# A change to a kernel

A Trainium2 kernel in raw Bass. Each change is traced through the code before it is run; then its result is given, and at the end why.

## The inputs

From the reference program:

~~~python
D_MODEL = 1024
BATCH = 1
SEQ = 128
DEPTH = 2
DEC_BATCH = 1
DEC_SEQ = 512
PAST_LEN = 128
GRID_W = 64
HEAD_DIM = 64
N_HEADS = D_MODEL // HEAD_DIM
H_RET = N_HEADS // 2
H_NA = N_HEADS - H_RET
RET_DK = HEAD_DIM
RET_DV = HEAD_DIM
RET_CHUNK = 128
WIN_R = 8
WIN_C = 16
NA_QB = 16
NA_KBW = NA_QB + WIN_C
NA_NCB = GRID_W // NA_QB
MLA_HEADS = N_HEADS
MLA_Q_LORA = 384
MLA_KV_LORA = 256
MLA_NOPE = 64
MLA_ROPE = 32
MLA_V = 64
MLA_SCALE = (MLA_NOPE + MLA_ROPE) ** -0.5
ROPE_BASE = 10000.0
D_FF = 4 * D_MODEL
Q_BLOCK = 128
N_A_LAYERS = (DEPTH + 1) // 2
N_C_LAYERS = DEPTH // 2
EPS = 1e-6
NEG_INF = -1e30
AC_IN = 2 * H_RET * RET_DK + 2 * H_RET * RET_DV + 3 * H_NA * HEAD_DIM
AC_OUT = H_RET * RET_DV + H_NA * HEAD_DIM
C_IN = MLA_Q_LORA + MLA_KV_LORA + MLA_ROPE
kernel_name = 'hybrid_retention_na_mla_flow_step'
~~~

The reference program's inputs, by name, type and shape:

~~~text
x_prompt: float32 [1, 128, 1024]
x_sample: float32 [1, 512, 1024]
state_ret_fwd: float32 [1, 1, 8, 64, 64]
state_ret_bwd: float32 [1, 1, 8, 64, 64]
cache_na_k: float32 [1, 1, 8, 128, 64]
cache_na_v: float32 [1, 1, 8, 128, 64]
cache_mla_ckv: float32 [1, 1, 128, 256]
cache_mla_kpe: float32 [1, 1, 128, 32]
c: float32 [1, 1024]
c_ctx: float32 [1024]
w_ada: float32 [2, 1024, 6144]
b_ada: float32 [2, 6144]
norm_gains: float32 [2, 4, 1024]
w_mlp_in: float32 [2, 1024, 4096]
w_mlp_out: float32 [2, 4096, 1024]
w_in_ac: float32 [1, 1024, 3584]
w_out_ac: float32 [1, 1024, 1024]
ret_decay_fwd: float32 [1, 8]
ret_decay_bwd: float32 [1, 8]
na_rpb: float32 [1, 8, 15, 31]
w_in_c: float32 [1, 1024, 672]
mla_q_norm: float32 [1, 384]
mla_kv_norm: float32 [1, 256]
w_uq: float32 [1, 384, 1536]
w_uk: float32 [1, 256, 1024]
w_uv: float32 [1, 256, 1024]
w_out_c: float32 [1, 1024, 1024]
~~~

## The kernel

This version passes the check below. Parts that the changes do not touch are left out, as marked.

~~~python
from contextlib import ExitStack
import concourse.bass as bass
from concourse import mybir
F32 = mybir.dt.float32
F32R = mybir.dt.float32r
ALU = mybir.AluOpType
ACT = mybir.ActivationFunctionType
AX = mybir.AxisListType
P = 128
D = 1024
KD = D // P
TL, TC = 512, 128
T = TL + TC
NP = 128
HALF = T // 2
ROWS, GRID_W = 8, 64
BLK = P // ROWS
NB = TL // P
# ... lines 19 to 22 left out
NKEY = KW * ROWS
RPB_R, RPB_C = 15, 31
KQ, KKV = 3, 2
ROPE = 32
DFF = 4096
CH = 8
NCH = DFF // (CH * P)
EPS = 1e-6
MLA_SCALE = 96 ** -0.5
LN2 = 0.6931471805599453
LOWEST = -3.0e38
STAGE = 4
PIECE = 1024
SHIFT1, SCALE1, GATE1, SHIFT2, SCALE2, GATE2 = range(6)
A1, G1, A2, G2 = range(4)
ROW_GAIN, ROW_C, ROW_CTX, ROW_QN, ROW_KVN, VROWS = 0, 64, 72, 80, 83, 85
# ... lines 39 to 57 stand in the diff
    out, at = {}, 0
    for row in table:
        out[row[0]] = at
        at += row[1]
# ... lines 62 to 66 left out
    for _, n, who in UNITS:
# ... lines 68 to 72 left out
def unit_tile(name, u):
    n = TILES[name]
    if KIND[name] in ("half0", "half1"):
# ... lines 76 to 94 stand in the diff
NORM_AT = first_of(NORMS)
NORM_NO = {name: n for n, (name, _) in enumerate(NORMS)}
NORM_K = dict(NORMS)
# ... lines 98 to 103 stand in the diff
PAIRS = NH // 2
N_NA = PAIRS * (NB + 1)
MLA_PAIRS = NH_MLA // 2
# ... lines 107 to 112 left out
ADA_RING = 3
# ... lines 114 to 117 left out
OPS = 2 * KD
IN_C = (3, 4, 5, 0, 1, 2)
GROUPS = tuple((0, j) for j in range(4, 12)) + tuple((1, j) for j in range(12))
G_AC, G_MLP0, G_ALL = 6, 18, 20
ACC = 3
HALVES = (((0, HALF, 0),), ((HALF, TL, 0), (TL, T, 1)))
V_BANKS = (0, 4, 5, 6, 7)
BIAS_W = ROWS * RPB_C + 24
GATE_AT = (12, 14, 16, 18)
# ... lines 127 to 140 stand in the diff
            for step, later in (("sum", 1), ("copy", 2), ("turn", 3), ("columns", 5)):
                steps[step, *units[at + later]] = (n + count) // (2 * OPS) - 1
        n += count
# ... lines 144 to 146 left out
def build(nc, i, o):
    top = ExitStack()
    with top:
# ... lines 150 to 153 left out
        def lay(offset, *rows):
            with ExitStack() as s:
                if offset:
                    sb(f"pad{len(pads)}", [P, offset * 256], stack=s)
                    pads.append(offset)
                return [sb(name, shape, dt, s) for name, shape, dt in rows]
# ... lines 160 to 165 left out
        def pair(g, rows=slice(0, P)):
            b = first_bank(g)
            return ps[rows, b:b + 2, 0:HALF]
        def single(g, rows=slice(0, P)):
            return ps[rows, first_bank(g), 0:HALF]
        def half(s):
            return slice(HALF * s, HALF * (s + 1))
        def two(ap):
            return ap.rearrange("p (n c) -> p n c", n=2)
# ... lines 175 to 191 left out
        stage = sb("stage", [P, STAGE, PIECE])
        w_hi = sb("w_hi", [P, 2, PIECE], F32R)
        w_lo = sb("w_lo", [P, 2, PIECE], F32R)
# ... lines 195 to 201 left out
        oT, kn, nv, state, fin, kd, rvc, kT, gate, rv = lay(
# ... lines 203 to 219 left out
        [dback] = lay(127, ("dback", [P, 1024], F32))
        [nkt] = lay(134, ("nkt", [P, NH, HD], F32))
        s32 = [sq[:, 0, 0:384], sq[:, 1, 0:384], nt[:, 0, 0:384], nt[:, 1, 0:384]]
# ... lines 223 to 237 stand in the diff
        peak_ctx, ident_r = w_lo[:, side[0], 752:864], w_lo[:, side[0], 896:1024]
        part_a = [nt[:, 1, 0:TL], rstd[:, 0:TL]]
# ... lines 240 to 246 stand in the diff
        decay_in, dist_in = sem("decay_in"), sem("dist_in")
        w_in = [sem(f"w_in{n}") for n in range(STAGE)]
# ... lines 249 to 251 left out
        w_hi_done, w_lo_done = sem("w_hi_done"), sem("w_lo_done")
        unit_done, act_evac, dve_evac = sem("unit_done"), sem("act_evac"), sem("dve_evac")
# ... lines 254 to 257 left out
        ada_acc, ada_red, row_out, row_t = [sem(n) for n in ("ada_acc", "ada_red", "row_out", "row_t")]
# ... lines 259 to 263 left out
        v_done, v_out = sem("v_done"), sem("v_out")
# ... lines 265 to 278 left out
        pc_t, pc_out, tok_t, tok_out, kmas_done, km_rope, qrope_done, vm_done, vm_out, km_zero = [
# ... lines 280 to 292 left out
            def link(self, instruction):
                self.n += 1
                instruction.then_inc(self.sem, 1)
                self.engine.wait_ge(self.sem, self.at + self.n)
# ... lines 297 to 340 left out
        def piece_width(n):
            for name, k in PIECES:
                if PIECE_AT[name] <= n < PIECE_AT[name] + k:
                    if name == "in_c" and IN_C[piece_tile(name, n - PIECE_AT[name])] == 5:
# ... lines 345 to 383 stand in the diff
                .then_inc(ada_in[n % ADA_RING], 16)
        def slab_place(m):
            return (slab_ac if m < SLABS * G_AC else slab_mlp)[:, m % 2]
# ... lines 387 to 400 left out
        def _(sp):
            def load_piece(name, j):
                n = PIECE_AT[name] + j
                src = piece_source(name, j)
                if n >= STAGE:
                    sp.wait_ge(w_lo_done, n - STAGE + 1)
                dst = stage[:, n % STAGE, 0:piece_width(n)].rearrange("p (k m) -> p k m", k=src.shape[1])
                sp.dma_start(dst, src).then_inc(w_in[n % STAGE], 16)
# ... lines 409 to 411 left out
            def load_slab(m):
                layer, group = GROUPS[m // SLABS]
                if m >= 2:
                    sp.wait_ge(ada_acc, SLAB_K * 2 * (m - 1))
# ... lines 416 to 419 left out
            def load_mlp(layer):
                ops, _ = ADA[layer]
                for name, _ in mlp_stages(layer):
                    for j in range(dict(PIECES)[name]):
                        load_piece(name, j)
# ... lines 425 to 432 stand in the diff
                at = rpb[:, ROWS - 1:ROWS, 0:1]
                src = bass.AP(at.tensor, at.offset, [[RPB_R * RPB_C, NH], [-RPB_C, ROWS], [1, ROWS * RPB_C]])
# ... lines 435 to 519 left out
            for a, b in ((0, 4), (4, 7), (7, 8)):
                sp.wait_ge(y_out, b)
                cols = slice(P * a, P * b)
                sp.dma_start(o["y_sample"][0, :, cols].rearrange("(b p) d -> p b d", p=P), ytok[:, 0:NB, cols])\
                    .then_inc(stored, 16)
                sp.dma_start(o["y_prompt"][0, :, cols], ytok[:, NB, cols]).then_inc(stored, 16)
            sp.wait_ge(stored, 16 * 12)
        @block.tensor
        def _(pe):
            mm = nc.tensor.matmul
            def free_pair(g):
# ... lines 531 to 533 left out
                if g >= back:
                    a, d = EVAC[g - back]
                    if a:
                        pe.wait_ge(act_evac, a)
                    if d:
                        pe.wait_ge(dve_evac, d)
            def unit(name, u, k_tiles, m, x_hi, x_lo, ready=None, base=0, wide=None, beside=None):
                wide = wide or m
# ... lines 542 to 549 stand in the diff
                    if ready:
                        ready(k, j)
                    for s in range(2) if only is None else (only,):
                        out = ps[0:m, first_bank(g) + (s if only is None else 0), 0:HALF]
# ... lines 554 to 557 left out
                last.then_inc(unit_done, 1)
            def sum_squares(name, s):
                at, n, out = NORM_AT[name], NORM_K[name], sums_at(name, s)
                pe.wait_ge(sq_done[s], at + 1)
                if n > 2:
                    pe.wait_ge(added[s], ADD_AT[name] + n - 2)
                for b, tokens in enumerate(blocks(s)):
                    mm(out[:, b:b + 1], rstd[:, tokens], ones[:, 0:1], start=b == 0, stop=False)
                pe.wait_ge(sq_done[s], at + n)
                for b, tokens in enumerate(blocks(s)):
                    last = mm(out[:, b:b + 1], sq[:, (n - 1) % 2, tokens], ones[:, 0:1], start=False, stop=b == 2)
                last.then_inc(sums_done[s], 1)
            def spread_root(name, s):
                no, out = NORM_NO[name], spread(name, s)
                pe.wait_ge(rs_ready[s], no + 1)
                for b, (a, c) in enumerate(((0, 0), (P, 0), (2 * P, HALF - 2 * P))):
                    w = min(P, HALF - a)
                    last = mm(out[:, a:a + w], rs[:, no % 2, 3 * s + b:3 * s + b + 1].to_broadcast([P, P]),
                              ident[:, P - w:P], start=True, stop=True)
                last.then_inc(rstd_done[s], 1)
# ... lines 578 to 647 left out
            for j in range(20):
# ... lines 649 to 651 left out
                if j == 19:
                    pe.wait_ge(act_evac, EVAC[18][0])
# ... lines 654 to 656 left out
            for part in range(2):
                for j in range(4):
                    n = PIECE_AT["rv"] + 4 * part + j
                    pe.wait_ge(w_lo_done, n + 1)
                    for b in range(5):
                        if part and j == 0:
                            pe.wait_ge(v_out, b + 1)
# ... lines 664 to 670 stand in the diff
                            last = mm(out, xh, wh, start=False, stop=k == KD - 1)
                        if part == 0 and j == 1 and b == 0:
                            turn_rows(2, 1)
                    last.then_inc(v_done, 1)
# ... lines 675 to 813 left out
            for t in range(N_NA + 3):
# ... lines 815 to 817 left out
                    na_turn(t - 2)
                if t >= 3:
# ... lines 820 to 827 stand in the diff
                    pe.wait_ge(o_lo_done, KD + k + 1 if layer else j + 1)
                x_hi, x_lo = (o_hi, o_lo) if layer else (h2_hi, h2_lo)
                for u in range(16):
                    unit(name, u, KD, P, x_hi, x_lo, ready=ready if u == 0 else None,
                         beside=sums_beside(f"y{layer}a", f"in{layer}m", 0, 5, u - 8))
            def mlp(layer):
                y_name, x_name = f"y{layer}a", f"in{layer}m"
                base = 40 * layer
                for name, c in mlp_stages(layer):
                    s = unit_tile(name, 0)[1] if c == 0 else None
                    for u in range(16 if c == NCH - 1 and name[0] == "d" else 8):
                        at = u + 8 * (name[0] == "d")
# ... lines 840 to 842 left out
                        else:
                            def ready(k, j):
                                pe.wait_ge(h2_lo_done, base + k + 1)
                            after = sums_beside(y_name, x_name, 1, 9, at) if s == 0 else None
                            if c == NCH - 1 and layer == 0:
                                after = sums_beside("y0m", "in1", 0, 5, u - 8)
                            elif c == NCH - 1 and u == 8:
                                after = {4: lambda: sum_squares("y1m", 0)}
                            elif c == NCH - 1 and u == 9:
                                after = {0: lambda: spread_root("y1m", 0)}
# ... lines 853 to 856 left out
            def ada_beside(layer, name, u):
                _, steps = ADA[layer]
# ... lines 859 to 876 left out
                j, s = unit_tile("in_c", u)
# ... lines 878 to 883 left out
            for h in range(NH_MLA):
# ... lines 885 to 890 left out
                if h == 6:
                    pe.wait_ge(cn_lo, 2 * KQ + KKV)
# ... lines 893 to 896 left out
            g0, n0 = UNIT_AT["uk"], PIECE_AT["uk"]
            for m in range(8):
                g, n = g0 + m, n0 + m // 4
                pe.wait_ge(w_lo_done, n + 1)
# ... lines 901 to 907 stand in the diff
                        mm(out, wl, xh, start=k == 0, stop=False)
                        mm(out, wh, xl, start=False, stop=False)
                        last = mm(out, wh, xh, start=False, stop=k == KKV - 1)
                last.then_inc(unit_done, 1)
            pe.wait_ge(act_evac, EVAC[UNIT_AT["uk"] + 7][0])
# ... lines 913 to 922 left out
            def rough_scores(p, e, b):
# ... lines 924 to 929 left out
                mm(ps[:, 1, 0:NP], q, k_hi[e][:, TL:T], start=True, stop=True).then_inc(a_s, 1)
            for j in range(12):
                s, b = j // 6, j % 6
                n = PIECE_AT["uv"] + s
                pe.wait_ge(w_lo_done, n + 1)
# ... lines 935 to 941 stand in the diff
                    mm(out, xl, wh, start=False, stop=False)
                    last = mm(out, xh, wh, start=False, stop=k == KKV - 1)
                last.then_inc(vm_done, 1)
# ... lines 945 to 1074 left out
        def _(act):
            chain = Chain(act, "act_chain")
            f = nc.scalar.activation
            def square(name, s, k, src):
# ... lines 1079 to 1084 left out
                f(dst, src, ACT.Square).then_inc(sq_done[s], 1)
            def square_root(name, s, features):
                no = NORM_NO[name]
                act.wait_ge(sums_done[s], no + 1)
                if no >= 2:
                    act.wait_ge(rstd_done[s], no - 1)
                f(rs[:, no % 2, 3 * s:3 * s + 3], sums_at(name, s), ACT.Sqrt, scale=1.0 / features, bias=eps[:])\
                    .then_inc(root_done[s], 1)
            def operand(name, s, k, out):
                act.wait_ge(h_full[s], KD * MOD_NO[name] + k + 1)
                f(out[:, k, half(s)], norm_place(name, s, k), ACT.Copy).then_inc(h_hi_done[s], 1)
            def y_square(name, stage, u):
                j, s = unit_tile(stage, u)
                act.wait_ge(dve_evac, EVAC[UNIT_AT[stage] + u][1])
                square(name, s, u % 8, yT[:, j, half(s)])
# ... lines 1100 to 1112 stand in the diff
                for n in split_after(UNIT_AT[name] + u):
                    act_split(act, n)
            def mod_rows(n):
# ... lines 1116 to 1118 left out
                f(modrow_a[:, n % 2, :], ps[0:2, n % 2, 0:ADA_W], ACT.Copy).then_inc(modrow_done, 1)
# ... lines 1120 to 1138 left out
            def row_copy(p, bank):
                act.wait_ge(ada_red, p + 1)
# ... lines 1141 to 1221 left out
            def na_copy(t, e):
# ... lines 1223 to 1226 left out
                f(pTA[:, 2 * (t % 2) + e, 0:w], ps[:, 4 + e, 0:w], ACT.Copy).then_inc(na_pt, 1)
            def head_pair_high(k):
# ... lines 1229 to 1232 left out
                f(h2_hi[:, k, :], oT[:, k, :], ACT.Copy).then_inc(o_hi_done, 1)
# ... lines 1234 to 1243 left out
            def up(name, u, v):
                g, (j, s) = UNIT_AT[name] + u, unit_tile(name, u)
                cols = slice(0, T) if s is None else half(s)
                act.wait_ge(unit_done, g + 1)
                if v >= 2:
                    act.wait_ge(h2_lo_done, v - 1)
                if s is None:
                    f(two(r32[:, v % 2, :]), pair(g), ACT.Relu).then_inc(act_evac, 1)
# ... lines 1252 to 1267 stand in the diff
                    row_copy(steps["copy", name, u], 6)
            def mlp(layer):
                y_name, x_name, v = f"y{layer}a", f"in{layer}m", 40 * layer
                for name, c in mlp_stages(layer):
                    early = c == 0 and unit_tile(name, 0)[1] == 0
                    for u in range(16 if c == NCH - 1 and name[0] == "d" else 8):
# ... lines 1274 to 1293 stand in the diff
            def past_copies():
                act.wait_ge(pc_t, 1)
                for k in range(KKV):
                    f(ckn[:, k, TL:TL + NP], ps[:, 6, P * k:P * (k + 1)], ACT.Copy)
                act.wait_ge(km_zero, 3)
                f(kmas[64:96, TL:TL + NP], ps[0:ROPE, 7, 0:P], ACT.Copy).then_inc(pc_out, 1)
            for u in range(12):
# ... lines 1301 to 1314 stand in the diff
                    square_root("cq", 0, KQ * P)
                if u in (9, 11):
                    s_ = u // 11
                    for k in range(KQ):
                        act.wait_ge(cn_full, KQ * s_ + k + 1)
                        f(cq_hi[:, k, half(s_)], nt[:, k % 2, half(s_)], ACT.Copy).then_inc(cn_hi, 1)
                if u == 9:
                    square_root("cq", 1, KQ * P)
                split("in_c", u)
# ... lines 1324 to 1329 stand in the diff
                elif u >= 10:
                    act.wait_ge(act_evac, EVAC[g][0])
# ... lines 1332 to 1337 left out
            act.wait_ge(act_evac, EVAC[UNIT_AT["in_c"] + 11][0])
            f(kmas[64:96, TL + NP:T + NP], cT[0:ROPE, 5, TL:T], ACT.Copy).then_inc(km_rope, 1)
            for h in range(NH_MLA):
                g = UNIT_AT["uq"] + h
                split("uq", h)
                act.wait_ge(unit_done, g + 1)
                if h == 0:
                    act.wait_ge(cn_lo, 2 * KQ)
                f(two(qm[96:P, h, :]), pair(g, slice(64, 96)), ACT.Copy, scale=MLA_SCALE).then_inc(q_plain, 1)
                f(two(qm[0:64, h, :]), pair(g, slice(0, 64)), ACT.Copy, scale=MLA_SCALE).then_inc(act_evac, 1)
                if h == 1:
                    act.wait_ge(pc_out, 1)
                    for k in range(KKV):
                        act.wait_ge(cn_full, 2 * KQ + k + 1)
                        f(ck_hi[:, k, :], ckn[:, k, :], ACT.Copy).then_inc(cn_hi, 1)
                if h == 7:
                    act.wait_ge(tok_t, 1)
                    f(tokc[:, 0:256], ps[:, 6, 0:256], ACT.Copy)
                    f(tokc[:, 256:288], ps[:, 7, 0:ROPE], ACT.Copy).then_inc(tok_out, 1)
# ... lines 1357 to 1432 left out
            for p in range(MLA_PAIRS):
                for i in range(10):
# ... lines 1435 to 1443 left out
                    if p == MLA_PAIRS - 1 and i == 3:
                        act.wait_ge(r_t, NH_MLA)
                        for n in range(2):
                            act_split(act, PIECE_AT["out1"] + n)
# ... lines 1448 to 1454 stand in the diff
                src = ps[:, 2 * (k % 2):2 * (k % 2) + 2, :].rearrange("p n c -> p (n c)")[:, 0:T]
                f(ytok[:, :, P * k:P * (k + 1)], src.rearrange("p (b f) -> p b f", b=5), ACT.Copy).then_inc(y_out, 1)
        @block.vector
        def _(dve):
            chain = Chain(dve, "dve_chain")
            link = chain.link
            tt, ts, stt = nc.vector.tensor_tensor, nc.vector.tensor_scalar, nc.vector.scalar_tensor_tensor
            def root(name, s):
                no = NORM_NO[name]
                dve.wait_ge(root_done[s], no + 1)
                nc.vector.reciprocal(rs[:, no % 2, 3 * s:3 * s + 3], rs[:, no % 2, 3 * s:3 * s + 3])\
                    .then_inc(rs_ready[s], 1)
            def residual(name, layer, which, r, s, k):
                first, cols = KD * r, half(s)
# ... lines 1469 to 1477 left out
            def modulate(name, layer, which, shift, s, k):
                cols = half(s)
# ... lines 1480 to 1715 left out
            def na_rowmin(t, e):
# ... lines 1717 to 1721 left out
                add = bm[:, n % 2, e, :] if b < NB else bm[:, 0, 0, NKEY:NKEY + NP]
                if t >= 2:
                    dve.wait_ge(na_e, 2 * (t - 2) + e + 1)
                nc.vector.tensor_tensor_reduce(s32[2 * (t % 2) + e][:, 0:w], ps[:, 2 * (t % 2) + e, 0:w], add, -1.0,
                                               -LOWEST, ALU.add, ALU.min, smA[:, 0, x:x + 1]).then_inc(na_max, 1)
            def na_norm(t, e):
# ... lines 1728 to 1730 left out
                ts(pA[:, x, 0:w], pA[:, x, 0:w], smA[:, 2, x:x + 1], None, ALU.mult).then_inc(na_p, 1)
# ... lines 1732 to 1738 left out
            for m in range(PAIRS):
                dve.wait_ge(gn_mm, m + 1)
                b = 4 + 2 * (m % 2)
                tt(two(oT[:, m, :]), two(oT[:, m, :]), ps[:, b:b + 2, 0:HALF], ALU.mult).then_inc(gn_done, 1)
# ... lines 1743 to 1749 left out
                if t >= 4:
                    na_store(t - 4)
# ... lines 1752 to 1775 stand in the diff
                v = 40 * layer
                ops, steps = ADA[layer]
                for name, c in mlp_stages(layer):
                    early = c == 0 and unit_tile(name, 0)[1] == 0
                    for u in range(16 if c == NCH - 1 and name[0] == "d" else 8):
                        if early and name[0] == "u" and u == 0:
                            for k in (6, 7):
# ... lines 1783 to 1820 stand in the diff
            def query_full(s, k):
                dve.wait_ge(rstd_done[s], NORM_NO["cq"] + 1)
# ... lines 1823 to 1831 left out
            for u in range(12):
                if u == 0:
                    for k in (6, 7):
                        modulate("in1", 1, A1, SHIFT1, 0, k)
                if u == 6:
# ... lines 1837 to 1843 stand in the diff
                    query_low(0, 0)
                    query_full(0, 2)
# ... lines 1846 to 2034 left out
            def norm_beside(x_name, s, at, residuals, tiles):
                for k in residuals.get(at, ()):
                    add_square(x_name, s, k)
                for k in tiles.get(at, ()):
                    low_part(x_name, s, k, hM_hi, hM_lo)
# ... lines 2040 to 2051 left out
            sweeps("y0m", "in1")
# ... lines 2053 to 2155 left out
    rope = np.concatenate([cos, sin, cos * MLA_SCALE, sin * MLA_SCALE]).astype(np.float32)
# ... lines 2157 to 2179 left out
~~~

## The check

Each version is built for the chip and then run in the instruction-level simulator with its race detector on. The run must end, and the outputs must be finite and agree with the reference within bounds. A version can fail by a data race, a semaphore race, a deadlock, NaN or inf, wrong values, a read of memory that it has not written, or a refusal by the build. The simulator fills memory that was never written with NaN and refuses most reads of bytes that still belong to an earlier tile.

## Change 1, to the kernel above

~~~diff
--- before.py
+++ after.py
@@ -39,19 +39,21 @@
 NORMS = (("in0", KD), ("y0a", KD), ("in0m", KD), ("y0m", KD), ("in1", KD), ("cq", KQ), ("ckv", KKV),
          ("y1a", KD), ("in1m", KD), ("y1m", KD))
 STAGES = (("ac", 20, "units", "a"), ("rv", 4, "values", ""), ("nv", 4, "values", ""), ("out0", 8, "sweeps", "a"),
-          ("up00", 8, "half0", "a"), ("down00", 8, "half0", "d"), ("up00b", 8, "half1", "a"),
-          ("down00b", 8, "half1", "d"), ("up01", 8, "units", "a"),
+          ("up00", 8, "half0", "a"), ("down00", 8, "half0", "a"), ("up00b", 8, "half1", "a"),
+          ("down00b", 8, "half1", "a"), ("up01", 8, "units", "a"),
           ("down01", 8, "units", "d"), ("up02", 8, "units", "a"), ("down02", 8, "units", "d"),
           ("up03", 8, "units", "a"), ("down03", 8, "sweeps", "d"),
           ("in_c", 6, "sweeps", "a"), ("uq", 8, "heads", "ad"), ("uk", 2, "keys", "a"), ("uv", 2, "values", ""),
           ("out1", 8, "sweeps", "a"),
-          ("up10", 8, "half0", "a"), ("down10", 8, "half0", "d"), ("up10b", 8, "half1", "a"),
-          ("down10b", 8, "half1", "d"), ("up11", 8, "units", "a"),
+          ("up10", 8, "half0", "a"), ("down10", 8, "half0", "a"), ("up10b", 8, "half1", "a"),
+          ("down10b", 8, "half1", "a"), ("up11", 8, "units", "a"),
           ("down11", 8, "units", "d"), ("up12", 8, "units", "a"), ("down12", 8, "units", "d"),
           ("up13", 8, "units", "a"), ("down13", 8, "sweeps", "d"))
 TILES = {name: n for name, n, _, _ in STAGES}
 KIND = {name: kind for name, _, kind, _ in STAGES}
-PIECES = tuple((name, 2 * n - 2 if kind == "sweeps" else n) for name, n, kind, _ in STAGES)
+KEEP = 5
+SECOND = {8: (3, 4, 5, 6, 7, 2, 1, 0), 6: (3, 4, 5, 2, 1, 0)}
+PIECES = tuple((name, 2 * n - KEEP if kind == "sweeps" else n) for name, n, kind, _ in STAGES)
 UNITS = tuple((name, {"units": n, "half0": n, "half1": n, "sweeps": 2 * n, "heads": 2 * n, "keys": 4 * n, "values": 0}[kind], who)
               for name, n, kind, who in STAGES)
 def first_of(table):
@@ -76,19 +78,50 @@
         return u, int(KIND[name][4])
     if KIND[name] != "sweeps":
         return u, None
-    if u < n:
-        return u, 0
-    return (n - 2 + u - n if u < n + 2 else 2 * n - 1 - u), 1
+    return (u, 0) if u < n else (SECOND[n][u - n], 1)
 def unit_piece(name, u):
     n = TILES[name]
     if KIND[name] == "heads":
         return u // 2
     if KIND[name] == "keys":
         return u // 4
-    return u if KIND[name] == "units" or u < n else u - 2
+    if u < n:
+        return u
+    tile = SECOND[n][u - n]
+    return tile if tile >= n - KEEP else u - KEEP
 def piece_tile(name, q):
     n = TILES[name]
-    return q if q < n else 2 * n - 3 - q
+    return q if q < n else SECOND[n][q + KEEP - n]
+def piece_used(n):
+    name = [x for x, k in PIECES if PIECE_AT[x] <= n][-1]
+    j = n - PIECE_AT[name]
+    if KIND[name] == "values":
+        return name, j
+    return "unit", max(UNIT_AT[name] + u for u in range(dict((x, k) for x, k, _ in UNITS)[name])
+                       if unit_piece(name, u) == j)
+def split_plan():
+    slots, before, after = [], [], []
+    free, last = {}, -1
+    for name, k in PIECES:
+        for j in range(k):
+            n = PIECE_AT[name] + j
+            wide = name in WIDE and (j >= 2 or name not in ENTRY)
+            allowed = range(2 + EXTRA * wide)
+            slot = min(allowed, key=lambda s: free.get(s, (-1, None)))
+            prior = free.get(slot, (-1, None))[1]
+            used, g = piece_used(n)
+            order = g if used == "unit" else UNIT_AT[name] - 1 + n / 1000
+            slots.append(slot)
+            before.append(prior)
+            at = -1
+            if prior is not None and piece_used(prior)[0] == "unit":
+                at = piece_used(prior)[1]
+            if name in ENTRY and j >= 2:
+                at = max(at, UNIT_AT[name] + (j - 1) // 2)
+            last = max(last, at)
+            after.append(last)
+            free[slot] = (order, n)
+    return slots, before, after
 def mlp_stages(layer):
     out = [(f"{part}{layer}0{late}", 0) for late in ("", "b") for part in ("up", "down")]
     return out + [(f"{part}{layer}{c}", c) for c in range(1, NCH) for part in ("up", "down")]
@@ -98,6 +131,11 @@
 ADD_AT = {name: sum(k - 2 for _, k in NORMS[:n]) for n, (name, _) in enumerate(NORMS)}
 PIECE_AT = first_of(PIECES)
 UNIT_AT = first_of(UNITS)
+EXTRA = 3
+WIDE = ("out0", "up00", "down00", "down03", "in_c", "out1", "up10", "down10", "down13")
+ENTRY = ("out0", "down03", "out1", "down13")
+SLOT, BEFORE, SPLIT_AFTER = split_plan()
+BY_HAND = tuple(range(PIECE_AT["out0"] + 2)) + (PIECE_AT["out1"], PIECE_AT["out1"] + 1)
 EVAC = evacuations()
 ADA = {}
 MOD_NO = {"in0": 0, "in0m": 1, "in1": 2, "in1m": 3}
@@ -127,14 +165,14 @@
 RES8, MOD8 = {1: (0, 1), 2: (2, 3), 3: (4, 5), 4: (6, 7)}, {6: (0, 1, 2), 7: (3, 4, 5)}
 RES6, MOD6 = {1: (0, 1, 2), 2: (3, 4, 5), 3: (6, 7)}, {5: (0, 1, 2)}
 RES16 = {n + 1: (n,) for n in range(KD)}
-MOD16 = {10: (0,), 11: (1, 2), 12: (3,), 13: (4, 5), 14: (6,), 15: (7,)}
+MOD16 = {11: (0,), 12: (1, 2), 13: (3, 4), 14: (5,), 15: (6, 7)}
 def ada_plan(layer):
     n, end = OPS * (G_AC if layer == 0 else G_MLP0), OPS * (G_MLP0 if layer == 0 else G_ALL)
     units = [(name, u) for name, c in mlp_stages(layer) for u in range(16 if c == NCH - 1 and name[0] == "d" else 8)]
-    rate = {f"up{layer}0": 0, f"down{layer}0": 0, f"up{layer}0b": 1, f"down{layer}0b": 2}
+    rate = {f"up{layer}0": 0, f"down{layer}0": 0, f"up{layer}0b": 0, f"down{layer}0b": 2}
     ops, steps = {}, {}
     for at, (name, u) in enumerate(units):
-        count = min(rate.get(name, 4 + (name[0] == "d")), end - n)
+        count = min(rate.get(name, 4 + 2 * (name[0] == "d")), end - n)
         if count:
             ops[name, u] = (n, count)
         if n // (2 * OPS) < (n + count) // (2 * OPS):
@@ -223,15 +261,17 @@
         hM_hi, hM_lo, r32, s2, h2_hi, h2_lo, yT = lay(
             0, ("hM_hi", [P, KD, T], F32R), ("hM_lo", [P, KD, T], F32R), ("r32", [P, 2, T], F32), ("s2", [P, 2, T], F32),
             ("h2_hi", [P, CH, T], F32R), ("h2_lo", [P, CH, T], F32R), ("yT", [P, KD, T], F32))
-        qm, km, vm, ck_hi, ck_lo, rope, kmas, ckn = lay(
+        qm, km, vm, ck_hi, ck_lo = lay(
             0, ("qm", [P, NH_MLA, T], F32), ("km", [P, NH_MLA, T + NP], F32), ("vm", [P, 6, D], F32),
-            ("ck_hi", [P, KKV, T + NP], F32R), ("ck_lo", [P, KKV, T + NP], F32R), ("rope", [P, T], F32),
-            ("kmas", [P, T + NP], F32), ("ckn", [P, KKV, T + NP], F32))
+            ("ck_hi", [P, KKV, T + NP], F32R), ("ck_lo", [P, KKV, T + NP], F32R))
+        rope, ckn = lay(68, ("rope", [P, T], F32), ("ckn", [P, KKV, T + NP], F32))
+        [kmas] = lay(134, ("kmas", [P, T + NP], F32))
         [cT] = lay(40, ("cT", [P, 6, T], F32))
         pastc, tokc, rt = lay(60, ("pastc", [P, 288], F32), ("tokc", [P, 288], F32), ("rt", [P, 2, T], F32))
         cq_hi, cq_lo = lay(88, ("cq_hi", [P, KQ, T], F32R), ("cq_lo", [P, KQ, T], F32R))
+        wx_hi, wx_lo = lay(110, ("wx_hi", [P, EXTRA, PIECE], F32R), ("wx_lo", [P, EXTRA, PIECE], F32R))
         pT, qB = lay(112, ("pT", [P, P_RING, TL], F32), ("qB", [P, 2, 2, TL], F32))
-        side = [(PIECE_AT["uv"] + e) % 2 for e in range(2)]
+        side = [SLOT[PIECE_AT["uv"] + e] for e in range(2)]
         k_hi = [w_hi[:, side[e], 0:T] for e in range(2)]
         q_hi = [w_lo[:, side[e], 0:TL] for e in range(2)]
         peak = [w_lo[:, side[e], T:T + 104] for e in range(2)]
@@ -240,7 +280,7 @@
         part_b = [sq[:, 0, 0:TL], sq[:, 1, 0:TL]]
         inv = nt[:, 0, 0:TL]
         [o8] = lay(40, ("o8", [P, KD, 2 * (T + NP)], F32R))
-        [xN] = lay(110, ("xN", [P, KD, T], F32))
+        [xN] = lay(20, ("xN", [P, KD, T], F32))
         [ytok] = lay(0, ("ytok", [P, 5, D], F32))
         const_in, rows_in, x_in = sem("const_in"), sem("rows_in"), sem("x_in")
         ada_in = [sem(f"ada_in{n}") for n in range(ADA_RING)]
@@ -345,39 +385,34 @@
                         return KD * 64
                     return 768 if name == "uq" else PIECE
             return PIECE
-        def piece_used(n):
-            name = [x for x, k in PIECES if PIECE_AT[x] <= n][-1]
-            j = n - PIECE_AT[name]
-            if name in ("rv", "nv"):
-                return v_done, j + 1 + 4 * (name == "nv")
-            if name == "uv":
-                return vm_done, 6 * (j + 1)
-            if name == "uk":
-                return unit_done, UNIT_AT["uk"] + 4 * (j + 1)
-            if name == "uq":
-                return unit_done, UNIT_AT["uq"] + 2 * j + 2
-            if KIND[name] == "sweeps" and j >= TILES[name] - 2:
-                return unit_done, UNIT_AT[name] + j + 3
-            return unit_done, UNIT_AT[name] + j + 1
+        def piece_done(n):
+            name, j = piece_used(n)
+            if name == "unit":
+                return unit_done, j + 1
+            return (vm_done, 6 * (j + 1)) if name == "uv" else (v_done, j + 1 + 4 * (name == "nv"))
+        def hi_place(n):
+            return w_hi[:, SLOT[n], :] if SLOT[n] < 2 else wx_hi[:, SLOT[n] - 2, :]
+        def lo_place(n):
+            return w_lo[:, SLOT[n], :] if SLOT[n] < 2 else wx_lo[:, SLOT[n] - 2, :]
         def act_split(act, n):
             if n >= PIECE_AT["end"]:
                 return
             width = piece_width(n)
             act.wait_ge(w_in[n % STAGE], 16 * (n // STAGE + 1))
-            if n >= 2:
-                used, count = piece_used(n - 2)
+            if BEFORE[n] is not None:
+                used, count = piece_done(BEFORE[n])
                 act.wait_ge(used, count)
-            nc.scalar.activation(w_hi[:, n % 2, 0:width], stage[:, n % STAGE, 0:width], ACT.Copy)\
+            nc.scalar.activation(hi_place(n)[:, 0:width], stage[:, n % STAGE, 0:width], ACT.Copy)\
                 .then_inc(w_hi_done, 1)
         def dve_split(dve, n):
             if n >= PIECE_AT["end"]:
                 return
             width = piece_width(n)
             dve.wait_ge(w_hi_done, n + 1)
-            nc.vector.tensor_tensor(w_lo[:, n % 2, 0:width], stage[:, n % STAGE, 0:width],
-                                    w_hi[:, n % 2, 0:width].bitcast(F32), ALU.subtract).then_inc(w_lo_done, 1)
+            nc.vector.tensor_tensor(lo_place(n)[:, 0:width], stage[:, n % STAGE, 0:width],
+                                    hi_place(n)[:, 0:width].bitcast(F32), ALU.subtract).then_inc(w_lo_done, 1)
         def split_after(g):
-            return [n + 2 for n in range(PIECE_AT["end"] - 2) if piece_used(n) == (unit_done, g + 1)]
+            return [n for n in range(PIECE_AT["end"]) if SPLIT_AFTER[n] == g and n not in BY_HAND]
         def load_ada(queue, n):
             src = i["w_ada"][0].rearrange("(k p) m -> p k m", p=P)
             queue.dma_start(ada_a[:, n % ADA_RING], src[:, :, ADA_W * n:ADA_W * (n + 1)])\
@@ -425,8 +460,8 @@
                         n, count = ops.get((name, j), (0, 0)) if j < 8 else (0, 0)
                         for o in range(n, n + count):
                             if o % (2 * SLAB_K) == 0:
-                                if layer and o == OPS * G_MLP0:
-                                    sp.wait_ge(unit_done, UNIT_AT["up10"])
+                                if o == OPS * (G_MLP0 if layer else G_AC):
+                                    sp.wait_ge(unit_done, UNIT_AT[f"down{layer}0"] + 8)
                                 load_slab(o // (2 * SLAB_K))
             def table_rows():
                 rpb = i["na_rpb"][0]
@@ -542,8 +577,8 @@
                 g, n, (_, only) = UNIT_AT[name] + u, PIECE_AT[name] + unit_piece(name, u), unit_tile(name, u)
                 pe.wait_ge(w_lo_done, n + 1)
                 free_pair(g)
-                hi, lo = [w[:, n % 2, 0:k_tiles * wide].rearrange("p (k m) -> p k m", k=k_tiles)[:, :, base:base + m]
-                          for w in (w_hi, w_lo)]
+                hi, lo = [w[:, 0:k_tiles * wide].rearrange("p (k m) -> p k m", k=k_tiles)[:, :, base:base + m]
+                          for w in (hi_place(n), lo_place(n))]
                 for j, k in enumerate(range(k_tiles)):
                     if beside and j in beside:
                         beside[j]()
@@ -664,7 +699,7 @@
                         for kk in range(2):
                             k = 2 * j + kk
                             xh, xl = [x[:, k, P * b:P * (b + 1)] for x in (hA_hi, hA_lo)]
-                            wh, wl = [w[:, n % 2, 512 * kk:512 * (kk + 1)] for w in (w_hi, w_lo)]
+                            wh, wl = [w[:, 512 * kk:512 * (kk + 1)] for w in (hi_place(n), lo_place(n))]
                             out = ps[:, V_BANKS[b], :]
                             mm(out, xh, wl, start=k == 0, stop=False)
                             mm(out, xl, wh, start=False, stop=False)
@@ -820,8 +855,8 @@
                     na_values(t - 3)
             def sums_beside(y_name, x_name, s, last_sums, at):
                 return {0: {4: lambda: sum_squares(y_name, s)}, 1: {0: lambda: spread_root(y_name, s)},
-                        last_sums: {4: lambda: sum_squares(x_name, s)},
-                        last_sums + 1: {0: lambda: spread_root(x_name, s)}}.get(at)
+                        last_sums: {6: lambda: sum_squares(x_name, s)},
+                        last_sums + 1: {4: lambda: spread_root(x_name, s)}}.get(at)
             def project_out(layer):
                 name = f"out{layer}"
                 def ready(k, j):
@@ -901,7 +936,7 @@
                 free_pair(g)
                 for k in range(KKV):
                     c = 512 * k + P * (m % 4)
-                    wh, wl = [w[:, n % 2, c:c + P] for w in (w_hi, w_lo)]
+                    wh, wl = [w[:, c:c + P] for w in (hi_place(n), lo_place(n))]
                     for s in range(2):
                         out = ps[:, first_bank(g) + s, 0:384]
                         xh, xl = [x[:, k, 384 * s:384 * (s + 1)] for x in (ck_hi, ck_lo)]
@@ -935,7 +970,7 @@
                 if j >= 4:
                     pe.wait_ge(vm_out, j - 3)
                 for k in range(KKV):
-                    wh, wl = [w[:, n % 2, 512 * k:512 * (k + 1)] for w in (w_hi, w_lo)]
+                    wh, wl = [w[:, 512 * k:512 * (k + 1)] for w in (hi_place(n), lo_place(n))]
                     xh, xl = [x[:, k, P * b:P * (b + 1)] for x in (ck_hi, ck_lo)]
                     out = ps[:, 4 + j % 4, :]
                     mm(out, xh, wl, start=k == 0, stop=False)
@@ -1100,13 +1135,14 @@
             def x_square(name, s, r, k):
                 act.wait_ge(x_done[s], KD * r + k + 1)
                 square(name, s, k, xT[:, k, half(s)])
-            def norm_beside(y_name, x_name, s, r, at, residuals, last, operands):
+            def roots_beside(y_name, x_name, s, at, last):
                 if at == 0:
                     square_root(y_name, s, D)
+                if at == last:
+                    square_root(x_name, s, D)
+            def tiles_beside(x_name, s, r, at, residuals, operands):
                 for k in residuals.get(at, ()):
                     x_square(x_name, s, r, k)
-                if at == last:
-                    square_root(x_name, s, D)
                 for k in operands.get(at, ()):
                     operand(x_name, s, k, hM_hi)
             def split(name, u):
@@ -1252,16 +1288,19 @@
                 else:
                     f(r32[:, v % 2, cols], single(g), ACT.Relu).then_inc(act_evac, 1)
                 act.wait_ge(act_evac, EVAC[g][0])
+                if s == 0:
+                    f(s2[:, v % 2, cols], r32[:, v % 2, cols], ACT.Square)
                 f(h2_hi[:, j, cols], r32[:, v % 2, cols], ACT.Square).then_inc(h2_hi_done, 1)
             def project_out(layer):
                 name, y_name, x_name = f"out{layer}", f"y{layer}a", f"in{layer}m"
                 for u in range(16):
-                    norm_beside(y_name, x_name, 0, 2 * layer, u - 8, RES8, 5, MOD8)
+                    roots_beside(y_name, x_name, 0, u - 8, 6)
                     split(name, u)
                     g, (j, s) = UNIT_AT[name] + u, unit_tile(name, u)
                     act.wait_ge(unit_done, g + 1)
                     square(y_name, s, u % 8, single(g))
                     f(yT[:, j, half(s)], single(g), ACT.Copy).then_inc(act_evac, 1)
+                    tiles_beside(x_name, 0, 2 * layer, u - 8, RES8, MOD8)
             def ada_beside(layer, name, u):
                 _, steps = ADA[layer]
                 if ("copy", name, u) in steps:
@@ -1274,20 +1313,32 @@
                         if early and name[0] == "u" and u == 0:
                             for k in (6, 7):
                                 operand(x_name, 0, k, hM_hi)
+                        at = u + 8 * (name[0] == "d")
+                        final = c == NCH - 1 and name[0] == "d"
                         if early:
-                            norm_beside(y_name, x_name, 1, 2 * layer, u + 8 * (name[0] == "d"), RES16, 9, MOD16)
+                            roots_beside(y_name, x_name, 1, at, 10)
+                        if final and layer == 0:
+                            roots_beside("y0m", "in1", 0, u - 8, 6)
+                        elif final and u == 8:
+                            square_root("y1m", 0, D)
                         ada_beside(layer, name, u)
-                        if c == NCH - 1 and name[0] == "d":
-                            if u:
-                                y_square(f"y{layer}m", name, u - 1)
-                            if layer == 0:
-                                norm_beside("y0m", "in1", 0, 1, u - 8, RES8, 5, MOD8)
-                            elif u == 8:
-                                square_root("y1m", 0, D)
+                        if name == f"down{layer}3" and u == 0:
+                            act.wait_ge(ada_acc, OPS * (G_ALL if layer else G_MLP0))
+                            act.wait_ge(ada_red, (G_ALL if layer else G_MLP0) // 2)
                         split(name, u)
                         if name[0] == "u":
                             up(name, u, v)
                             v += 1
+                        elif c == 0:
+                            g, (j, s) = UNIT_AT[name] + u, unit_tile(name, u)
+                            act.wait_ge(unit_done, g + 1)
+                            f(yT[:, j, half(s)], single(g), ACT.Copy).then_inc(act_evac, 1)
+                        elif final:
+                            y_square(f"y{layer}m", name, u)
+                        if early:
+                            tiles_beside(x_name, 1, 2 * layer, at, RES16, MOD16)
+                        if final and layer == 0:
+                            tiles_beside("in1", 0, 1, u - 8, RES8, MOD8)
             head_pair_high(7)
             project_out(0)
             mlp(0)
@@ -1301,14 +1352,13 @@
                 g, (j, s) = UNIT_AT["in_c"] + u, unit_tile("in_c", u)
                 j = IN_C[j]
                 if u == 0:
-                    y_square("y0m", "down03", 15)
                     for k in (6, 7):
                         operand("in1", 0, k, hM_hi)
                 if u == 6:
                     for k in range(3, KD):
                         operand("in1", 1, k, hM_hi)
                 if u < 6:
-                    norm_beside("y0m", "in1", 1, 1, u, RES6, 4, MOD6)
+                    roots_beside("y0m", "in1", 1, u, 5)
                 if u == 6:
                     past_copies()
                 if u == 7:
@@ -1324,6 +1374,8 @@
                 act.wait_ge(unit_done, g + 1)
                 m = 64 if j == 5 else P
                 f(cT[0:m, j, half(s)], single(g, slice(0, m)), ACT.Copy).then_inc(act_evac, 1)
+                if u < 6:
+                    tiles_beside("in1", 1, 1, u, RES6, MOD6)
                 if j < KQ:
                     act.wait_ge(act_evac, EVAC[g][0])
                     square("cq", s, (u - 3) % 3, cT[:, j, half(s)])
@@ -1448,7 +1500,6 @@
             pair_high(MLA_PAIRS - 1)
             project_out(1)
             mlp(1)
-            y_square("y1m", "down13", 15)
             square_root("y1m", 1, D)
             for k in range(KD):
                 act.wait_ge(y_t, k + 1)
@@ -1752,24 +1803,28 @@
             def split(name, u):
                 for n in split_after(UNIT_AT[name] + u):
                     dve_split(dve, n)
-            def norm_beside(y, x, s, at, residuals, last, tiles):
+            def roots_beside(y_name, x_name, s, at, last):
                 if at == 0:
-                    root(y[0], s)
+                    root(y_name, s)
+                if at == last:
+                    root(x_name, s)
+            def tiles_beside(y, x, s, at, residuals, tiles):
                 if at == 1 and s:
                     dve.wait_ge(h_lo_done[0], KD * (MOD_NO[x[0]] + 1))
                 for k in residuals.get(at, ()):
                     residual(*y, s, k)
-                if at == last:
-                    root(x[0], s)
                 for k in tiles.get(at, ()):
                     modulate(*x, s, k)
+            def norm_beside(y, x, s, at, residuals, last, tiles):
+                roots_beside(y[0], x[0], s, at, last)
+                tiles_beside(y, x, s, at, residuals, tiles)
             def project_out(layer):
                 name = f"out{layer}"
                 y, x = (f"y{layer}a", layer, G1, 2 * layer), (f"in{layer}m", layer, A2, SHIFT2)
                 for u in range(16):
                     if u == 8:
                         dve.wait_ge(act_evac, EVAC[UNIT_AT[name] + 7][0])
-                    norm_beside(y, x, 0, u - 8, RES8, 5, MOD8)
+                    norm_beside(y, x, 0, u - 8, RES8, 6, MOD8)
                     split(name, u)
             def mlp(layer):
                 y, x = (f"y{layer}a", layer, G1, 2 * layer), (f"in{layer}m", layer, A2, SHIFT2)
@@ -1783,38 +1838,38 @@
                                 modulate(*x, 0, k)
                             dve.wait_ge(act_evac, EVAC[UNIT_AT[f"out{layer}"] + 15][0])
                         if early:
-                            norm_beside(y, x, 1, u + 8 * (name[0] == "d"), RES16, 9, MOD16)
+                            norm_beside(y, x, 1, u + 8 * (name[0] == "d"), RES16, 10, MOD16)
                         if (name, u) in ops:
                             ada_ops(*ops[name, u])
                         if ("columns", name, u) in steps:
                             mod_pair(steps["columns", name, u], 6)
+                        g, (j, s) = UNIT_AT[name] + u, unit_tile(name, u)
+                        cols = slice(0, T) if s is None else half(s)
                         if c == NCH - 1 and layer == 0 and name[0] == "d":
-                            norm_beside(("y0m", 0, G2, 1), ("in1", 1, A1, SHIFT1), 0, u - 8, RES8, 5, MOD8)
+                            roots_beside("y0m", "in1", 0, u - 8, 6)
+                        elif name == "down13" and u == 8:
+                            root("y1m", 0)
+                        if name[0] == "d" and c:
+                            dve.wait_ge(unit_done, g + 1)
+                            if s is None:
+                                y_, p_ = two(yT[:, j, :]), pair(g)
+                            else:
+                                y_, p_ = yT[:, j, half(s)], single(g)
+                            tt(y_, y_, p_, ALU.add).then_inc(dve_evac, 1)
+                        if c == NCH - 1 and layer == 0 and name[0] == "d":
+                            tiles_beside(("y0m", 0, G2, 1), ("in1", 1, A1, SHIFT1), 0, u - 8, RES8, MOD8)
                         elif c == NCH - 1 and name[0] == "d":
-                            if u == 8:
-                                root("y1m", 0)
                             for k in RES8.get(u - 8, ()):
                                 last_tile(k, 0, xN_first)
                         split(name, u)
-                        g, (j, s) = UNIT_AT[name] + u, unit_tile(name, u)
-                        cols = slice(0, T) if s is None else half(s)
                         if name[0] == "u":
-                            dve.wait_ge(act_evac, EVAC[g][0])
-                            link(tt(s2[:, v % 2, cols], r32[:, v % 2, cols], r32[:, v % 2, cols], ALU.mult))
+                            if s != 0:
+                                dve.wait_ge(act_evac, EVAC[g][0])
+                                link(tt(s2[:, v % 2, cols], r32[:, v % 2, cols], r32[:, v % 2, cols], ALU.mult))
                             v += 1
                             dve.wait_ge(h2_hi_done, v)
                             tt(h2_lo[:, j, cols], s2[:, (v - 1) % 2, cols], h2_hi[:, j, cols].bitcast(F32), ALU.subtract)\
                                 .then_inc(h2_lo_done, 1)
-                            continue
-                        dve.wait_ge(unit_done, g + 1)
-                        if s is None:
-                            y_, p_ = two(yT[:, j, :]), pair(g)
-                        else:
-                            y_, p_ = yT[:, j, half(s)], single(g)
-                        if c == 0:
-                            nc.vector.tensor_copy(y_, p_).then_inc(dve_evac, 1)
-                        else:
-                            tt(y_, y_, p_, ALU.add).then_inc(dve_evac, 1)
             dve.wait_ge(stored, 16 * 4)
             project_out(0)
             mlp(0)
@@ -1837,7 +1892,7 @@
                     for k in range(3, KD):
                         modulate("in1", 1, A1, SHIFT1, 1, k)
                 if u < 6:
-                    norm_beside(("y0m", 0, G2, 1), ("in1", 1, A1, SHIFT1), 1, u, RES6, 4, MOD6)
+                    norm_beside(("y0m", 0, G2, 1), ("in1", 1, A1, SHIFT1), 1, u, RES6, 5, MOD6)
                 if u == 7:
                     root("cq", 0)
                 if u == 9:
~~~

### Trace

1. Hunks in order.
- The STAGES evacuator for down00, down00b, down10 and down10b goes from "d" to "a".
- KEEP=5 and SECOND change the second sweep; `unit_piece`, `piece_tile` and PIECES follow.
- `piece_used` and `split_plan` build SLOT, BEFORE and SPLIT_AFTER over five weight slots. BY_HAND is new.
- MOD16 and the ada rates change.
- rope and ckn move to 68 KiB, kmas to 134, xN to 20. wx_hi and wx_lo appear at 110.
- Splits and PE reads use `hi_place`/`lo_place`.
- The slab wait of SP changes.
- `sums_beside` runs at j=6 and j=4.
- ACT and DVE split `norm_beside` in two. ACT squares s2 for s==0, copies c==0 down units and runs `y_square` in the same iteration. DVE adds before its tiles.

2. Does the piece numbering agree with itself? With n=8, units 8..15 take tiles 3,4,5,6,7,2,1,0. Unit 8 gives piece 3. Unit 13 gives tile 2, below n-KEEP=3, so piece 8; `piece_tile(8)`=SECOND[8][5]=2. Unit 15 gives piece 10, tile 0. For in_c, unit 11 gives piece 6 and `piece_tile(6)`=SECOND[6][5]=0. Counts are 11 and 7, as 2n-5. These agree.

3. Can a split come too late and deadlock? In out0, pieces 0 and 1 sit in slots 0 and 1, and pieces 2,3,4 in slots 2,3,4, with SPLIT_AFTER u0, u1, u1. Piece 5 takes slot 0 after max(u0, u2)=u2, and piece 6 follows at u2. Piece 7 takes slot 2 at u3, and is used at u7. Piece 8 takes slot 3 after u8 (piece 3's last use) and is used at u13. Piece 9 follows u9 and serves u14; piece 10 follows u10 and serves u15. up00 starts from u11 on. Every split precedes its unit.

4. Do the narrow stages stay sane? For down03, pieces 0 and 1 follow the last up03 pieces, and the wide slots were last used in down00. For uq, which is narrow, `last` is at most in_c unit 11 for pieces 0 and 1. uv pieces 0 and 1 replace uk pieces 0 and 1, so `side` holds two different values below 2. The order key `UNIT_AT-1 + n/1000` keeps the rv and nv pieces alternating.

5. Does BY_HAND drop a split? Everything below out0+2 is removed from `split_after`. The loops over ac, rv and nv are left out, so whether they call `act_split` directly is not visible. For out1, `act_split(act, PIECE_AT["out1"] + n)` is printed, which matches its entry.

6. Are slot overwrites ordered? ACT waits `piece_done(BEFORE[n])`, the last unit that reads the slot; DVE waits `w_hi_done, n + 1`, which follows it. Both halves are guarded against PE.

7. The 110..134 KiB region. yT ends at 110 (20+20+5+5+20+20+20), so wx does not touch the MLP buffers. ck_hi at 112 is written at uq h==1 after every in_c unit, when the wide slots are dead. vm, pT and qB are consumed before `pair_high(MLA_PAIRS - 1)` ends, and out1's wide splits come after that. Slabs: SP waits `UNIT_AT[f"down{layer}0"] + 8` before the first MLP slab, and ACT waits ada_acc and ada_red before the splits of down03 unit 0. At out0 the retention buffers are left out; ACT reaches that split only after `head_pair_high(7)`. DVE also waits on `stored`, ACT does not, and whether a stored source lies in wx_hi cannot be seen.

8. Do ada operations end before the ACT wait? Layer 0 runs 96 to 288: down00b 16 gives 112, up01 144, down01 192, up02 224, down02 272, and up03 units 0..3 reach 288. The sum is at up03 u4, the copy at u5, the turn at u6, the columns at down03 u0. ACT has done its copy before it waits for ada_acc 288 and ada_red 9. Layer 1: 16 in down10b and 16 in up11. SP's wait on down00 needs no slab, since its own rate is 0. No cycle.

9. Moved tiles. xN 20..40 lies on hM_lo; it is first written after root("y1m", 0), which follows sums that PE issues in down13 unit 8, after up13. ytok ends at 20. ckn at 70.5 is written from in_c unit 6, after PE is past down03, so h2_lo is dead. kmas at 134..137 is above wx_lo. rope at 68..70.5 overlaps h2_hi tile 7 and h2_lo tile 0; its DMA is among the left-out lines, near pastc at 60, which lies on h2_hi too and must already be held back. Over km heads 9..12, rope and ckn sit as rt and pastc already do.

10. s2 written by ACT: `f(s2[...], ACT.Square)` carries no increment; the next ACT instruction increments h2_hi_done, and DVE reads s2 after `h2_hi_done, v`. The skill's PSUM page calls the ScalarE queue strict FIFO, and the printed `past_copies` relies on the same chain for ckn. The slot's former reader is covered by `h2_lo_done, v - 1`. r32 is read after `act_evac, EVAC[g][0]`.

11. yT copied by ACT in down00: half 0 was last read by DVE residuals, and ACT has waited x_done in `x_square`. Half 1 is read at positions 1..8, before down00b, through the same wait. DVE's first add, down01 u0, follows `dve.wait_ge(act_evac, EVAC[g][0])` in up01, where s is None, and that count covers every down00b copy.

12. Norm ordering in down03. Unit 8: ACT takes the root after PE's sums at j=4, which need sq_done 8 from unit 7, now in iteration 7. DVE does `root`, then its add, then ACT's `y_square` passes. Unit 13 issues the second sums at j=6; residuals end at 12. At unit 14 ACT and DVE take roots first, and PE spreads at j=4. DVE's modulate of tile 4 may need ACT's operand 0, which comes after `y_square(14)`, whose dve_evac DVE has already given. No circle.

13. Early MLP: sums at 9, roots at 10, spread at 10, tiles at 11..15 covering 0..7. RES16 ends at 8. In in_c the roots are at 5, with tiles 0..2 in the same step and the rest at u==6. The sums position of in_c is left out; the old root at 4 fits sums at 4 and spread at 5, which the new root at 5 serves.

14. Weighing: no printed line gives a fault. The riskiest new access is the wide slots at 110..134, closed for the slabs by `act.wait_ge(ada_acc, ...)` and SP's wait on down00. The rope load and the stored buffers remain unseen; if one failed it would be a data race. The forecast is a pass.

Verdict before the run: it passes the check (chance of passing: 72 in 100).

### Result

The version passed the check. It also gave the right result on a Trainium2 chip.

## Why change 1 passed

A near version read memory that it had not written, or went out of bounds:

~~~text
RuntimeError: Attempt to read data for sbuf tensor wx_lo (id: 107) accessed memory that's potentially conflicting with
  - rope (line 191, 
~~~

From that version to this one:

~~~diff
--- before.py
+++ after.py
@@ -133,5 +133,5 @@
 UNIT_AT = first_of(UNITS)
 EXTRA = 3
-WIDE = ("out0", "up00", "down00", "down03", "in_c", "uq", "out1", "up10", "down10", "down13")
+WIDE = ("out0", "up00", "down00", "down03", "in_c", "out1", "up10", "down10", "down13")
 ENTRY = ("out0", "down03", "out1", "down13")
 SLOT, BEFORE, SPLIT_AFTER = split_plan()
@@ -262,8 +262,9 @@
             0, ("hM_hi", [P, KD, T], F32R), ("hM_lo", [P, KD, T], F32R), ("r32", [P, 2, T], F32), ("s2", [P, 2, T], F32),
             ("h2_hi", [P, CH, T], F32R), ("h2_lo", [P, CH, T], F32R), ("yT", [P, KD, T], F32))
-        qm, km, vm, ck_hi, ck_lo, rope, kmas, ckn = lay(
+        qm, km, vm, ck_hi, ck_lo = lay(
             0, ("qm", [P, NH_MLA, T], F32), ("km", [P, NH_MLA, T + NP], F32), ("vm", [P, 6, D], F32),
-            ("ck_hi", [P, KKV, T + NP], F32R), ("ck_lo", [P, KKV, T + NP], F32R), ("rope", [P, T], F32),
-            ("kmas", [P, T + NP], F32), ("ckn", [P, KKV, T + NP], F32))
+            ("ck_hi", [P, KKV, T + NP], F32R), ("ck_lo", [P, KKV, T + NP], F32R))
+        rope, ckn = lay(68, ("rope", [P, T], F32), ("ckn", [P, KKV, T + NP], F32))
+        [kmas] = lay(134, ("kmas", [P, T + NP], F32))
         [cT] = lay(40, ("cT", [P, 6, T], F32))
         pastc, tokc, rt = lay(60, ("pastc", [P, 288], F32), ("tokc", [P, 288], F32), ("rt", [P, 2, T], F32))
~~~

The easiest break was the placement of the five-slot weights. `lay(110, ...)` puts wx_hi at 110..122 KiB and wx_lo at 122..134.

In the near version the MLA buffers ran on from 0: qm 40, km 48, vm 24, ck_hi 6 and ck_lo 6 KiB end at 124. That put rope at 124..126.5 and kmas at 126.5..129.5, both inside wx_lo, and ckn at 129.5..135.5, on wx_lo up to 134. "uq" was also in WIDE. The message names a read of wx_lo whose bytes rope had claimed. The reader was likely a matmul of in_c or uq; the message does not say which.

This version has `rope, ckn = lay(68, ...)`, giving 68..70.5 and 70.5..76.5, clear of rt, which ends at 67.25. `[kmas] = lay(134, ...)` begins where wx_lo ends. ck_hi and ck_lo still cover 112..124. Dropping "uq" from WIDE ends the wide reads, until out1, with in_c, before `f(ck_hi[:, k, :], ckn[:, k, :], ACT.Copy)` at uq head 1.

The deciding rule comes from the message and the check: the simulator refuses most reads, as the old tensor, of bytes taken over by another tensor. Neither of the two edits was run alone.

The trace in hindsight. Step 7 decided it, with step 9: the first places wx above yT's end at 110 and has ck_hi written after the last in_c unit; the second puts kmas above wx_lo and rope and ckn on km heads 9..12. Recounted, these hold, as do the 288 ada operations of step 8.

Step 5 rested on left-out split loops. Step 7 left open the retention and `stored` buffers under wx_hi. Step 9 guessed that the rope load "must already be held back", and step 13 took the in_c sums position from the old root. The pass settles these doubts for the simulated schedule. Step 10 leaned on the strict FIFO of the ScalarE queue for an uncounted write of s2, which the simulator run accepted.

To carry over. When a change adds weight slots in a hand-laid region, add up in bytes every other layout that crosses it, and check that each run of stages allowed to use the new slots ends before the next write of each overlapping buffer, and that its splits come after the last use of that buffer before it.
